# A change to a kernel

A Trainium2 kernel in Tile. Each change is traced through the code before it is run; then its result is given, and at the end why.

## The inputs

From the reference program:

~~~python
D_MODEL = 2048
BATCH = 1
SEQ = 256
DEPTH = 2
CTX_LEN = 256
GRID_W = 64
N_MIXERS = 3
RMS_EPS = 1e-6
F32 = jnp.float32
DN_DK = 128
DN_DV = 128
DN_HK = D_MODEL // 128
DN_HV = 2 * DN_HK
DN_QK = DN_HK * DN_DK
DN_VW = DN_HV * DN_DV
DN_CONV_CH = 2 * DN_QK + DN_VW
DN_CONV_K = 5
DN_CHUNK = 64
DN_PROJ = DN_CONV_CH + DN_VW + 4 * DN_HV
DA_DK = 128
DA_H = D_MODEL // (2 * DA_DK)
DA_QK = 2 * DA_H * DA_DK
DA_VW = DA_H * 2 * DA_DK
DA_PROJ = 2 * DA_QK + 2 * DA_VW
DA_BLOCK = 128
ROPE_THETA = 10000.0
NA_DH = 128
NA_H = D_MODEL // NA_DH
NA_W = NA_H * NA_DH
NA_PROJ = 4 * NA_W
NA_WR = 8
NA_WC = 16
kernel_name = 'hybrid_dit_deltanet_diffattn_natten'
_drawn_inputs = setup_inputs
def setup_inputs(seed: int = 0) -> dict:
    key = jax.random.key(seed)
    ks = iter(jax.random.split(key, 32))
    nrm = lambda shape, scale: jax.random.normal(next(ks), shape, F32) * scale
    n_dn = len(range(0, DEPTH, N_MIXERS))
    n_da = len(range(1, DEPTH, N_MIXERS))
    n_na = len(range(2, DEPTH, N_MIXERS))
    x = nrm((BATCH, SEQ, D_MODEL), 1.0)
    c = nrm((BATCH, D_MODEL), 1.0)
    ctx = nrm((BATCH, CTX_LEN, D_MODEL), 1.0)
    c_ctx = nrm((D_MODEL,), 1.0)
    norm_w = 1.0 + nrm((DEPTH, D_MODEL), 0.02)
    ada_w = nrm((DEPTH, D_MODEL, 3 * D_MODEL), D_MODEL ** -0.5)
    ada_b = nrm((DEPTH, 3 * D_MODEL), 0.02)
    dn_w_in = nrm((n_dn, D_MODEL, DN_PROJ), D_MODEL ** -0.5)
    dn_conv_w = nrm((n_dn, DN_CONV_CH, DN_CONV_K), DN_CONV_K ** -0.5)
    dn_a_log = jnp.log(jax.random.uniform(next(ks), (n_dn, 2, DN_HV), F32, 1.0, 16.0))
    dt = jnp.exp(jax.random.uniform(next(ks), (n_dn, 2, DN_HV), F32, math.log(1e-3), math.log(1e-1)))
    dn_dt_bias = dt + jnp.log(-jnp.expm1(-dt))
    dn_onorm_w = 1.0 + nrm((n_dn, DN_DV), 0.02)
    dn_w_out = nrm((n_dn, DN_VW, D_MODEL), DN_VW ** -0.5)
    da_w_in = nrm((n_da, D_MODEL, DA_PROJ), D_MODEL ** -0.5)
    da_lambda = nrm((n_da, 4, DA_DK), 0.1)
    da_subln_w = 1.0 + nrm((n_da, 2 * DA_DK), 0.02)
    da_w_out = nrm((n_da, DA_VW, D_MODEL), DA_VW ** -0.5)
    na_w_in = nrm((n_na, D_MODEL, NA_PROJ), D_MODEL ** -0.5)
    na_rpb = nrm((n_na, NA_H, 2 * NA_WR - 1, 2 * NA_WC - 1), 0.1)
    na_w_out = nrm((n_na, NA_W, D_MODEL), NA_W ** -0.5)
    final_norm_w = 1.0 + nrm((D_MODEL,), 0.02)
    return {'x': x, 'c': c, 'ctx': ctx, 'c_ctx': c_ctx,
            'norm_w': norm_w, 'ada_w': ada_w, 'ada_b': ada_b,
            'dn_w_in': dn_w_in, 'dn_conv_w': dn_conv_w, 'dn_a_log': dn_a_log, 'dn_dt_bias': dn_dt_bias,
            'dn_onorm_w': dn_onorm_w, 'dn_w_out': dn_w_out,
            'da_w_in': da_w_in, 'da_lambda': da_lambda, 'da_subln_w': da_subln_w, 'da_w_out': da_w_out,
            'na_w_in': na_w_in, 'na_rpb': na_rpb, 'na_w_out': na_w_out,
            'final_norm_w': final_norm_w}
def setup_inputs(seed=0):
    import zlib
    import numpy as np
    out = dict(_drawn_inputs(seed))
    spreads = {}
    factors = {'norm_w': 3.875,
     'dn_onorm_w': 5.545,
     'da_lambda': 7.695,
     'da_subln_w': 8.0,
     'final_norm_w': 2.876}
    for name, (base, spread) in spreads.items():
        noise = np.random.default_rng([zlib.crc32(name.encode()), seed]).standard_normal(out[name].shape)
        drawn = base * np.exp(spread * noise) if base else spread * noise
        out[name] = __import__('jax').numpy.asarray(drawn.astype(out[name].dtype))
    for name, factor in factors.items():
        out[name] = (out[name] * factor).astype(out[name].dtype)
    return out
~~~

## The kernel

This version passes the check below. Parts that the changes do not touch are left out, as marked.

~~~python
import math
from contextlib import ExitStack
import numpy as np
import concourse.bass as bass
import concourse.tile as tile
from concourse import mybir
from concourse._compat import with_exitstack
F32 = mybir.dt.float32
F32R = mybir.dt.float32r
F16 = mybir.dt.float16
BF16 = mybir.dt.bfloat16
AF = mybir.ActivationFunctionType
ALU = mybir.AluOpType
AX = mybir.AxisListType
PSUM = bass.MemoryType.PSUM
DRAM = bass.MemoryType.DRAM
P = 128
T = 512
NCH = 4
US = 129 * P
EPS = 1e-6
LAM_INIT = 0.8 - 0.6 * math.exp(-0.3)
ORDER = ((0, 1, 2, 3), (1, 0, 3, 2))
C_ID, C_ONE, C_TRI, C_GA, C_MAIN = 0, 128, 256, 512, 1024
# ... lines 25 to 49 left out
def body(ctx, tc, D, d, out):
    nc = tc.nc
    KT = D // P
    G = KT
    HV = 2 * KT
    NB = 4 * HV
    DAH = KT // 2
    NU = 2 * HV
    def pool(name, bufs=1, space=None, side=None, **kw):
        if space is not None:
            kw["space"] = space
        if side is not None:
            kw["side"] = side
        return tc.tile_pool(name=name, bufs=bufs, **kw)
# ... lines 64 to 66 left out
    def mm(o, l, r, start=True, stop=True):
        nc.tensor.matmul(o, l, r, start=start, stop=stop)
    cs = cst.tile([P, C_MAIN], F32, name="cs")
# ... lines 70 to 73 left out
    mhalf = cst.tile([P, 8], F32, name="mhalf")
    nc.vector.memset(mhalf, -0.5)
    def rsqrt_small(o, i, n, mul, eps, tag="rs_t"):
        tmp = cst.tile([P, 8], F32, name=tag, tag=tag, bufs=2)
        nc.vector.tensor_scalar(tmp[:, :n], i, mul, eps, ALU.mult, ALU.add)
        nc.gpsimd.tensor_tensor(o, tmp[:, :n], mhalf[:, :n], ALU.pow)
    def load_small(name, shape, src, pl=None):
        t = (pl or cst).tile(shape, F32, name=name)
        nc.sync.dma_start(t, src)
        return t
# ... lines 84 to 86 left out
    ab1 = cst.tile([P, 2, KT], F32, name="ab1")
    nc.vector.tensor_scalar(ab1, ab[:, :, KT:2 * KT], 1.0, None, ALU.add)
    abw = cst.tile([P, 2, KT], F32, name="abw")
    nc.vector.tensor_tensor(abw, ab1, nw, ALU.mult)
    shv = [cst.tile([P, KT, 2], F32, name=f"shv{l}") for l in range(2)]
    scv = [cst.tile([P, KT, 2], F32, name=f"scv{l}") for l in range(2)]
    gtv = [cst.tile([P, KT, 2], F32, name=f"gtv{l}") for l in range(2)]
    def raw_tile(src, nm):
        r = wp.tile([P, 512], F32, tag="raw", name=nm, bufs=4)
        n = src.shape[1]
        nc.sync.dma_start(r[:, :n], src)
        return r
    def ada_put(l, ct, ps, act=False):
        kind, k = divmod(ct, KT)
        o = (shv, scv, gtv)[kind][l][:, k, :]
        if act:
            sc, bi = (nw[:, l, k:k + 1], abw[:, l, k:k + 1]) if kind == 1 else (1.0, ab[:, l, ct:ct + 1])
            nc.scalar.activation(o, ps, AF.Identity, scale=sc, bias=bi)
        elif kind == 1:
            nc.vector.tensor_scalar(o, ps, ab1[:, l, k:k + 1], nw[:, l, k:k + 1], ALU.add, ALU.mult)
        else:
            nc.vector.tensor_scalar(o, ps, ab[:, l, ct:ct + 1], None, ALU.add)
    def ada_part(l, ct, q, cr, acc, NK):
        r = wp.tile([P, NK], F32, tag="ra", name=f"aw{l}_{ct}_{q}", bufs=2)
        nc.scalar.dma_start(r, d["adaw"][l, ct, :, q * NK:(q + 1) * NK])
        for s in range(2):
            pr = wp.tile([P, NK], F32, tag="rp", name=f"rp{l}_{ct}_{q}{s}", bufs=1)
            nc.gpsimd.tensor_tensor(pr, r, cr[:, s], ALU.mult)
            nc.scalar.activation(pr, pr, AF.Copy, accum_out=acc[:, s, q:q + 1])
    def ada_fin(l, ct, acc):
        m = cst.tile([P, 2], F32, name=f"am{l}_{ct}", tag="am", bufs=2)
        nc.vector.tensor_reduce(m, acc, AX.X, ALU.add)
        ada_put(l, ct, m)
    def ada_late(lcs):
        for _ in ada_pieces(lcs):
            pass
    def ada_pieces(lcs):
        NK = 256
        NQ = D // NK
        accs = {lc: cst.tile([P, 2, NQ], F32, name=f"al{lc[0]}_{lc[1]}", tag="al", bufs=5) for lc in lcs}
        for q in range(NQ):
            yield
            cr = wp.tile([P, 2, NK], F32, name=f"cr{lcs[0]}{q}", tag="cr", bufs=2)
            for s in range(2):
                nc.scalar.dma_start(cr[:, s], sc_d[s:s + 1, q * NK:(q + 1) * NK].to_broadcast([P, NK]))
            for lc in lcs:
                ada_part(*lc, q, cr, accs[lc], NK)
        for lc in lcs:
            ada_fin(*lc, accs[lc])
    def ada_load(l, pr, pl, tag, bufs):
        W = 8 * P
        for q in range(2 * D // W):
            r = pl.tile([P, W], F32, tag=tag, name=f"ar{l}_{pr}{q}", bufs=bufs)
            o = q * W % D
            nc.sync.dma_start(r, d["adaw"][l, 2 * pr + q * W // D, :, o:o + W])
            for k in range(W // 256):
                yield r[:, k * 256:(k + 1) * 256]
    def ada_pair(l, pr, rs, ps, pl):
        for kt, r in enumerate(rs):
            j = 32 * (kt % 4)
            mm(ps[j:j + 32, :256], sc2[:, kt, :], r, kt < 4, kt >= KT - 4)
        row = pl.tile([P, 256], F32, tag="arow", name=f"arow{l}_{pr}", bufs=1)
        nc.scalar.copy(row, ps[:, :256])
        for hf in range(2):
            mm(ps[:, 256 + 2 * hf:258 + 2 * hf], row[:, hf * P:(hf + 1) * P], sel4)
        for hf in range(2):
            ada_put(l, 2 * pr + hf, ps[:, 256 + 2 * hf:258 + 2 * hf], True)
    def split(hi, lo, src, lo_eng="pool"):
        nc.scalar.copy(hi, src)
        e = nc.gpsimd if lo_eng == "pool" else nc.vector
        e.tensor_tensor(lo, src, hi.bitcast(F32), ALU.subtract)
    dve_lo = [False]
    step_ = [256]
    def w_pieces(src, nm):
        n = src.shape[1]
        sub = 512
        ss = step_[0]
        for q in range(n // sub):
            r = raw_tile(src[:, q * sub:(q + 1) * sub], f"{nm}r{q}")
            for e in range(0, sub, ss):
                hi, lo = (wp.tile([P, ss], F32R, tag=f"w{x}", name=f"{nm}{x}{q}{e}", bufs=3) for x in ("hi", "lo"))
                split(hi, lo, r[:, e:e + ss], "dve" if dve_lo[0] and q % 2 == 0 else "pool")
                yield q * sub + e, ss, hi, lo
    def rstd_rows(acc, ntok, ptile, dg):
        nt = ntok // P
        ps = ptile()
        for i in range(nt):
            mm(ps[:, i:i + 1], acc[:, i * P:(i + 1) * P], ones[:, 0:1])
        rt = cst.tile([P, 4], F32, name="rr_t", bufs=2)
        rsqrt_small(rt[:, :nt], ps[:, :nt], nt, 1.0 / D, EPS)
        nc.vector.tensor_tensor(dg[:, :nt], ident.unsqueeze(1).to_broadcast([P, nt, P]),
                                rt[:, :nt].unsqueeze(2).to_broadcast([P, nt, P]), ALU.mult)
        ps2 = ptile()
        mm(ps2[:, :ntok], ones, dg[:, :nt].rearrange("p a b -> p (a b)"))
        return ps2[:, :ntok]
    def make_h(x, kt, rrow, l, hhi, hlo, tmp, eng):
        t = tmp.tile([P, T], F32, tag="mh", name=f"mh{l}_{kt}", bufs=2)
        for s, xs in enumerate(x):
            sl = slice(s * 256, (s + 1) * 256)
            eng.tensor_tensor(t[:, sl], xs, rrow[:, sl], ALU.mult)
            nc.scalar.activation(t[:, sl], t[:, sl], AF.Identity,
                                 bias=shv[l][:, kt, s:s + 1], scale=scv[l][:, kt, s:s + 1])
        nc.scalar.copy(hhi[:, kt, :], t)
        nc.vector.tensor_tensor(hlo(kt), t, hhi[:, kt, :].bitcast(F32), ALU.subtract)
    yd = dram.tile([HV, P, T], F32, name="yd")
    xs_d = dram.tile([KT, P, T], F32, name="xs_d")
    sc_d = dram.tile([2, D], F32, name="sc_d")
    mb_d = [dram.tile([8, US], F16, name=f"mb_d{i}") for i in range(2)]
    tu_d = [[dram.tile([8, US], F16, name=f"tu_d{i}{j}") for j in range(2)] for i in range(2)]
    gc_d = dram.tile([NCH, NU, P], F32, name="gc_d")
    hp = pool("hp", reuse_waits="tile")
    hpool = hp.__enter__()
    hhi = hpool.tile([P, KT, T], F32R, name="hhi")
    hlo = {}
    def hl(kt):
        if kt not in hlo:
            hlo[kt] = hpool.tile([P, T], F32R, tag="hlo", name=f"hlo{kt}", bufs=KT)
        return hlo[kt]
    psm_cm = pool("psm", space=PSUM, reuse_waits="tile")
    psm = psm_cm.__enter__()
    def pt_(tag, bufs):
        return psm.tile([P, T], F32, tag=tag, name=tag, bufs=bufs)
    pj = lambda: pt_("pj", 2)
    tr = lambda: pt_("tr", 1)
    iv = lambda: pt_("iv", 2)
    gq = lambda: pt_("gq", 1)
    def sb():
        return psm.tile([P, 2, 2, P], F32, tag="sb", name="sb", bufs=1)
    def so():
        return psm.tile([P, 2, 2, P], F32, tag="so", name="so", bufs=1)
    gp_cm = pool("gp", side="right")
    gp = gp_cm.__enter__()
    gct, eg, kd, egl, lnb = (gp.tile([P, NCH, 2, HV], F32, name=n) for n in ("gct", "eg", "kd", "egl", "lnb"))
    zt = gp.tile([P, P], F16, name="zt")
    nc.vector.memset(zt, 0.0)
    t0_cm = pool("t0", reuse_waits="tile")
    t0 = t0_cm.__enter__()
    HKT = KT // 2
    sc2 = t0.tile([P, KT, 32], F32, name="sc2")
    nc.vector.memset(sc2, 0.0)
    cth = t0.tile([P, KT, 2], F32, name="cth")
    nc.scalar.activation(cth, cT, AF.Tanh, scale=0.5)
    nc.vector.scalar_tensor_tensor(cth, cth, 1.0, cT, ALU.add, ALU.mult)
    nc.vector.tensor_scalar(sc2[:, :, 0:2], cth, 0.5, None, ALU.mult)
    sel4 = t0.tile([P, 2], F32, name="sel4")
    nc.vector.tensor_reduce(sel4, ident.rearrange("p (j s) -> p s j", s=32)[:, :2, :], AX.X, ALU.add)
    W2 = 2 * D // P
    rc = gp.tile([P, W2], F32, name="rc")
    nc.sync.dma_start(rc, d["crow"].rearrange("s (p i) -> (s p) i", i=W2))
    rth = t0.tile([P, W2], F32, name="rth")
    nc.scalar.activation(rth, rc, AF.Tanh, scale=0.5)
    nc.vector.scalar_tensor_tensor(rc, rth, 1.0, rc, ALU.add, ALU.mult)
    nc.vector.tensor_scalar(rc, rc, 0.5, None, ALU.mult)
    ta_cm = pool("ta", reuse_waits="tile")
    EARLY = [("ba", d["wba"], so()), ("k0", d["win"][0, 1], pj()), ("q0", d["win"][0, 0], pj())]
    if NB < P:
        EARLY = EARLY[1:]
    early = {n: (ps if len(ps.shape) == 2 else ps.rearrange("p a b i -> p (a b i)")) for n, _, ps in EARLY}
    hh = lambda kt: hhi[:, kt, :]
    SK = 2
    acc0 = t0.tile([P, T], F32, name="acc0")
    rrow0 = t0.tile([P, T], F32, name="rrow0")
    xt = [hpool.tile([P, T], F32, tag="hlo", name=f"xt{kt}", bufs=KT) for kt in range(KT)]
    ta = ta_cm.__enter__()
    with tc.high_priority():
        for kt in range(KT):
            nc.sync.dma_start(xt[kt], d["xT"][:, kt])
        nc.scalar.activation(acc0, xt[0], AF.Square)
        for kt in range(1, KT):
            sq = ta.tile([P, T], F32, tag="mh", name=f"sq{kt}", bufs=2)
            nc.scalar.activation(sq, xt[kt], AF.Square)
            nc.vector.tensor_tensor(acc0, acc0, sq, ALU.add)
        nc.scalar.copy(rrow0, rstd_rows(acc0, T, iv, ta.tile([P, 4, P], F32, name="rr_dg0")))
        np_ = 0
        for k0 in range(0, KT, SK):
            for kind in range(2):
                pr = kind * HKT + k0 // 2
                ada_pair(0, pr, ada_load(0, pr, ta, "ar", 8), (gq, tr)[np_ % 2](), ta)
                np_ += 1
            for kt in range(k0, k0 + 2):
                make_h((xt[kt][:, 0:256], xt[kt][:, 256:512]), kt, rrow0, 0, hhi, hl, ta, nc.gpsimd)
            for n, src, _ in EARLY:
                w = SK * P
                r = ta.tile([P, w], F32, tag="er", name=f"e{n}r{k0}", bufs=6)
                nc.sync.dma_start(r, src[:, k0 * P:k0 * P + w])
                hi = ta.tile([P, w], F32R, tag="eh", name=f"e{n}h{k0}", bufs=6)
                lo = ta.tile([P, w], F32R, tag="el", name=f"e{n}l{k0}", bufs=6)
                split(hi, lo, r)
                for k in range(SK):
# ... lines 276 to 280 left out
        ta_cm.__exit__(None, None, None)
        convw = load_small("convw", [P, 4 * KT, 5], d["convw"], gp)
        adt = load_small("adt", [P, 2, 2, HV],
                         d["adt"].to_broadcast([P, NB]).rearrange("p (k d h) -> p k d h", k=2, d=2), gp)
    t0_cm.__exit__(None, None, None)
    lv = cst.tile([P, 3, P], F32, name="lv")
    nc.sync.dma_start(lv, d["consts"][:, C_LV + 4 * P:C_LV + 7 * P].rearrange("p (l i) -> p l i", l=3))
    e16 = cst.tile([P, 16, 16], F32, name="e16")
# ... lines 289 to 293 left out
    onw_h = cst.tile([P, 1], F32, name="onw_h")
    nc.vector.tensor_scalar(onw_h, onw, 0.5, None, ALU.mult)
    sw_h = cst.tile([P, 2], F32, name="sw_h")
# ... lines 297 to 312 left out
    def gates(ps):
        sh = [P, NCH, 2, HV]
        HOME = dict(t1="at0", bt="at0", e1="at1", u1="at1", w1="at2", t0="at2", e0="O0", u0="O0", w0="O1", g="O1",
                    raw="x", be="x", beta="y", kt="y", baT="S", r0="kx", r1="ma", ea="gt_ea", z="at0")
        homes = {}
        def tl(name, shape):
            h = HOME[name]
            tag, bufs = h.rstrip("012"), {"a": 3, "O": 2}.get(h[0], 1)
            if len(shape) != 4 or shape[1] != NCH:
                return dl.tile(shape, F32, name="gt_" + name, tag=tag, bufs=bufs)
            if h not in homes:
                homes[h] = [dl.tile([P, 2] + sh[1:], F32, name="gt_" + h, tag=tag, bufs=bufs), 0]
            t, k = homes[h]
            homes[h][1] += 1
            return t[:, k]
        if ps is None:
# ... lines 329 to 332 left out
            bh = dl.tile([P, KT, P], F32R, name="bh", tag="th", bufs=2)
            bl = dl.tile([P, KT, P], F32R, name="bl", tag="th", bufs=2)
            split(bh, bl, z)
            ps = so().rearrange("p a b i -> p (a b i)")
            for kt in range(KT):
                mm(ps, bh[:, kt, :], hh(kt), kt == 0, False)
                mm(ps, bh[:, kt, :], hl(kt), False, False)
                mm(ps, bl[:, kt, :], hh(kt), False, kt == KT - 1)
        baT = tl("baT", [P, T])
        nc.vector.tensor_copy(baT, ps)
        pt = gq()
        for c in range(NCH):
            nc.tensor.transpose(pt[:, c * P:(c + 1) * P], baT[:, c * P:(c + 1) * P], ident)
        ba = pt.rearrange("p (c x) -> p c x", c=NCH)[:, :, :NB].rearrange("p c (d k h) -> p c d k h", d=2, k=2)
        n = NCH * 2 * HV
        fl = lambda a: a.rearrange("p c d h -> p (c d h)")
        wide = lambda a: a.unsqueeze(1).to_broadcast(sh)
        t2 = [tl(f"t{k}", sh) for k in range(2)]
        bt = tl("bt", sh)
        nc.vector.tensor_tensor(t2[1], ba[:, :, :, 1, :], wide(adt[:, 1]), ALU.add)
        nc.vector.tensor_copy(bt, ba[:, :, :, 0, :])
        ea = tl("ea", [P, 2, HV])
        nc.scalar.activation(ea, adt[:, 0], AF.Exp)
        nc.vector.tensor_scalar(ea, ea, -1.0, None, ALU.mult)
        def softplus(k):
            t, e, u, w = t2[k], tl(f"e{k}", sh), tl(f"u{k}", sh), tl(f"w{k}", sh)
            nc.scalar.activation(e, t, AF.Abs)
            nc.scalar.activation(e, e, AF.Exp, scale=-1.0)
            nc.vector.tensor_scalar(u, e, 2.0, None, ALU.add)
            nc.vector.reciprocal(w, u)
            nc.vector.tensor_tensor(u, e, w, ALU.mult)
            nc.vector.tensor_tensor(e, u, u, ALU.mult)
            nc.vector.tensor_scalar(w, e, 2.0 / 17.0, None, ALU.mult)
            for m in (15, 13, 11, 9, 7, 5, 3):
                nc.vector.scalar_tensor_tensor(fl(w), fl(w), 2.0 / m, fl(e), ALU.add, ALU.mult)
            nc.vector.scalar_tensor_tensor(fl(w), fl(w), 2.0, fl(u), ALU.add, ALU.mult)
            nc.vector.scalar_tensor_tensor(fl(w), fl(t), 0.0, fl(w), ALU.max, ALU.add)
            return w
        w = softplus(1)
        g = tl("g", sh)
        nc.vector.tensor_tensor(g, w, wide(ea), ALU.mult)
        tri = lambda dd: cs[:, C_TRI + dd * P:C_TRI + (dd + 1) * P]
        for a in range(2):
            p3 = (gq, tr)[a]()
            for c in range(2):
                for dd in range(2):
                    q = 2 * c + dd
                    mm(p3[:HV, q * P:(q + 1) * P], g[:, 2 * a + c, dd, :], tri(dd))
            r = tl(f"r{a}", [HV, 4, P])
            nc.scalar.copy(r.rearrange("p q i -> p (q i)"), p3[:HV])
            nc.sync.dma_start(gc_d[2 * a:2 * a + 2].rearrange("c (d h) i -> h (c d) i", d=2), r)
        p1 = so().rearrange("p a b i -> p (a b i)")
        p1v = p1[:, :n].rearrange("p (c d h) -> p c d h", c=NCH, d=2)
        for dd in range(2):
            for c in range(NCH):
                mm(p1v[:, c, dd, :], tri(dd), g[:, c, dd, :])
        mm(p1[:, n:2 * n], ones, fl(g))
        nc.vector.tensor_scalar(t2[0], bt, -1.0, None, ALU.mult)
        nc.vector.tensor_scalar(lnb, softplus(0), -1.0, None, ALU.mult)
        tc.keep_in_program_order(nc.scalar.activation(eg, p1v, AF.Exp))
        tc.keep_in_program_order(nc.scalar.dma_start(sc_d.rearrange("s (p i) -> (s p) i", i=W2), rc))
        nc.scalar.activation(egl, p1[:, n:2 * n].rearrange("p (c d h) -> p c d h", c=NCH, d=2), AF.Exp)
        raw = tl("raw", sh)
        nc.vector.tensor_copy(raw, p1v)
        nc.vector.tensor_tensor(gct, raw, lnb, ALU.subtract)
        e = tl("be", sh)
        nc.scalar.activation(e, bt, AF.Exp, scale=-1.0)
        nc.vector.tensor_scalar(e, e, 1.0, None, ALU.add)
        beta = tl("beta", sh)
        nc.vector.reciprocal(beta, e)
        t = tl("kt", sh)
        nc.vector.tensor_tensor(fl(t), p1[:, n:2 * n], fl(raw), ALU.subtract)
        nc.scalar.activation(t, t, AF.Exp)
        nc.vector.tensor_tensor(kd, t, beta, ALU.mult)
    gates(early.get("ba"))
    full = lambda a: a.rearrange("u (j i) -> j u i", i=P)[:P]
    diag = lambda a: bass.AP(tensor=a[:].tensor, offset=a[:].offset, ap=[[16 * P + 16, 64], [P, 16], [1, 16]])
    for i in range(2):
        for j in range(2):
            nc.sync.dma_start(full(tu_d[i][j]), zt.unsqueeze(1).to_broadcast([P, 8, P]))
    def conv_silu(ps, ci, nm):
        y = dl.tile([P, 2, 256], F32, tag="cy", name=f"cy{nm}", bufs=1)
        pv = ps.rearrange("p (s t) -> p s t", s=2)
        w = lambda k: convw[:, ci, k:k + 1]
        nc.scalar.activation(y, pv, AF.Copy, scale=w(2))
        for k in (0, 1, 3, 4):
            o = k - 2
            ys = slice(max(0, -o), 256 - max(0, o))
            xs = slice(max(0, o), 256 - max(0, -o))
            nc.vector.scalar_tensor_tensor(y[:, :, ys], pv[:, :, xs], w(k), y[:, :, ys], ALU.mult, ALU.add)
        yf = y.rearrange("p s t -> p (s t)")
        th = dl.tile([P, T], F32, tag="th", name=f"th{nm}", bufs=2)
        nc.scalar.activation(th, yf, AF.Tanh, scale=0.5)
        return yf, th
    def silu2(o, th, y):
        nc.vector.scalar_tensor_tensor(o, th, 1.0, y, ALU.add, ALU.mult)
    class Event:
        def __init__(self):
            self.at = None
    class Res:
        def __init__(self, n):
            self.free = n
    evs = {}
    def ev(*k):
        return evs.setdefault(k, Event())
    res = {k: Res(n) for k, n in dict(pj=2, th=2, kT=3, qT=3, v=3, sz0=2,
                                      sz1=2, gq=1, m=4, uf=8, at=3).items()}
    class Drive:
        def __init__(self):
            self.now = 0.0
            self.live = []
        def add(self, prio, gen, lat=0.0):
            self.live.append([prio, self.now + lat, gen, None])
        def set(self, *k, lat=0.0):
            ev(*k).at = self.now + lat
        def ok(self, x):
            w = x[3]
            if isinstance(w, Event):
                return w.at is not None and w.at <= self.now
            if isinstance(w, tuple):
                return res[w[0]].free >= w[1]
            return x[1] <= self.now
        def step(self, x):
            if isinstance(x[3], tuple):
                res[x[3][0]].free -= x[3][1]
            x[3] = None
            r = next(x[2], None)
            if r is None:
                self.live.remove(x)
            elif isinstance(r, Event) or isinstance(r[0], str):
                x[3] = r
            else:
                self.now += r[0]
                x[1] = self.now + r[1]
        def run(self):
            while self.live:
                rd = [x for x in self.live if self.ok(x)]
                if rd:
                    self.step(min(rd, key=lambda x: x[0]))
                    continue
                ts = [x[1] for x in self.live if x[3] is None]
                ts += [x[3].at for x in self.live if isinstance(x[3], Event) and x[3].at is not None]
                ts = [t for t in ts if t > self.now]
                assert ts, [(x[0], x[3]) for x in self.live]
                self.now = min(ts)
    dr = Drive()
    LX = 1.8
    def free(k, n=1, lat=0.0):
        if lat:
            dr.add(0, later(k, n), lat)
        else:
            res[k].free += n
    def later(k, n):
        res[k].free += n
        return
        yield
    def post_k(g, ps):
# ... lines 490 to 497 left out
        kT = dl.tile([P, NCH, P], F32, tag="kT", name=f"kT{g}", bufs=3)
        kt_ = dl.tile([P, NCH, P], F32, tag="ktok", name=f"ktok{g}", bufs=3)
        pt = tr()
        for c in range(NCH):
            nc.tensor.transpose(pt[:, c * P:(c + 1) * P], th[:, c * P:(c + 1) * P], ident)
        free("th")
        ssk = dl.tile([P, 4], F32, tag="ssk", name=f"ssk{g}", bufs=2)
        jk = dl.tile([P, P], F32, tag="jk", name=f"jk{g}", bufs=1)
        for c in range(NCH):
            nc.scalar.activation(jk, pt[:, c * P:(c + 1) * P], AF.Square, accum_out=ssk[:, c:c + 1])
        rk = dl.tile([P, 4], F32, tag="rk", name=f"rk{g}", bufs=2)
        rsqrt_small(rk, ssk, 4, 1.0, 4e-6)
        for c in range(NCH):
            nc.scalar.activation(kt_[:, c], pt[:, c * P:(c + 1) * P], AF.Copy, scale=rk[:, c:c + 1])
        yield 0.87, 6.0 * LX
        pt2 = tr()
        for c in range(NCH):
            nc.tensor.transpose(pt2[:, c * P:(c + 1) * P], kt_[:, c], ident)
        nc.vector.tensor_copy(kT, pt2.rearrange("p (c i) -> p c i", c=NCH))
        sts[g].update(kT=kT, ktok=kt_)
        yield 0.87, 1.5 * LX
        dr.set("kT", g)
    def post_q(g, ps):
# ... lines 521 to 523 left out
        qT = dl.tile([P, NCH, P], F32, tag="qT", name=f"qT{g}", bufs=3)
        rq = dl.tile([P, 4], F32, tag="rq", name=f"rq{g}", bufs=3)
# ... lines 526 to 534 left out
        pq = tr()
        for c in range(NCH):
            mm(pq[:, c:c + 1], q2[:, c * P:(c + 1) * P], ones[:, 0:1])
        free("th")
# ... lines 539 to 542 left out
    def post_z(g, h, ps):
        yield (f"sz{h}", 1)
        yield ("th", 1)
        z = dl.tile([P, T], F32, tag=f"sz{h}", name=f"sz{g}{h}", bufs=2)
        th = dl.tile([P, T], F32, tag="th", name=f"zth{g}{h}", bufs=2)
        nc.scalar.activation(th, ps, AF.Tanh, scale=0.5)
        silu2(z, th, ps)
        free("th")
        free("pj")
        sts[g].setdefault("sz", {})[h] = z
        dr.set("sz", g, h)
    def post_v(g, h, ps):
        if h == 0:
            yield ("v", 2)
            sts[g]["v"] = [dl.tile([P, 2, 2, P], F32, tag="v", name=f"v{g}{i}", bufs=3) for i in range(2)]
            dr.set("vt", g)
        else:
            yield ev("vt", g)
        yield ("th", 1)
        y, th = conv_silu(ps, 2 * KT + 2 * g + h, f"g{g}v{h}")
        silu2(th, th, y)
        free("pj")
        dr.set("conv", g, f"v{h}")
        yield 0.0, 8.0 * LX
        v = sts[g]["v"]
        pv = tr()
        for c in range(NCH):
            nc.tensor.transpose(pv[:, c * P:(c + 1) * P], th[:, c * P:(c + 1) * P], ident)
        free("th")
        pvv = pv.rearrange("p (c i) -> p c i", c=NCH)
        for i in range(2):
            nc.scalar.activation(v[i][:, :, h, :], pvv[:, 2 * i:2 * i + 2], AF.Copy, scale=0.5)
        yield 0.87, 2.0 * LX
        dr.set("v", g, h)
    def filler():
        seq = [("k", 0), ("q", 0), ("v0", 0), ("v1", 0), ("k", 1)]
        for g in range(G):
            seq += [("z0", g), ("z1", g), ("q", g + 1), ("v0", g + 1), ("v1", g + 1), ("k", g + 2)]
        for kind, g in seq:
            if g >= G:
                continue
            slot = dict(q=0, k=1, v0=2, v1=3, z0=4, z1=5)[kind]
            nm = f"g{g}{kind}"
            key = f"{kind[0]}{g}{kind[1:]}"
            if key in early:
                ps = early[key]
                res["pj"].free -= 1
            else:
                yield ("pj", 1)
                ps = pj()
                for off, step, hi, lo in w_pieces(d["win"][g, slot], nm):
                    for k in range(step // P):
                        kt = off // P + k
                        ks = slice(k * P, (k + 1) * P)
                        mm(ps, hi[:, ks], hh(kt), kt == 0, False)
                        mm(ps, hi[:, ks], hl(kt), False, False)
                        mm(ps, lo[:, ks], hh(kt), False, kt == KT - 1)
                        yield 0.65, 0.0
            post = dict(k=post_k, q=post_q).get(kind)
            dr.add(4, post(g, ps) if post else (post_z if kind[0] == "z" else post_v)(g, int(kind[1]), ps), 0.2)
    def quad(t):
        return t.rearrange("p (u i) -> p u i", u=4)
    def decay(g, c, s, tag):
        gr = dl.tile([P, 4, P], F32, tag=tag, name=f"{tag}{g}{c}", bufs=1)
        gsrc = gc_d[c].rearrange("(d h) i -> d h i", d=2)
        for dd in range(2):
            nc.sync.dma_start(gr[:, 2 * dd:2 * dd + 2, :],
                              gsrc[dd:dd + 1, 2 * g:2 * g + 2, :].rearrange("d h i -> d (h i)").to_broadcast([P, 2 * P])
                              .rearrange("p (h i) -> p h i", h=2))
        for u in range(4):
            dd, h = divmod(u, 2)
            j = 2 * g + h
            nc.vector.tensor_scalar(gr[:, u], gr[:, u], gct[:, c, dd, j:j + 1], lnb[:, c, dd, j:j + 1],
                                    ALU.subtract, ALU.min)
        nc.scalar.activation(gr, gr, AF.Exp)
        return gr
    def scaled(o, gr, pg, s, nm):
        gm = dl.tile([P, 2, P], F32, tag="gm", name=f"gm{s}{nm}", bufs=1)
        nc.vector.tensor_tensor(gm, pg.unsqueeze(1).to_broadcast([P, 2, P]), gam[:, s], ALU.mult)
        nc.vector.tensor_tensor(o.rearrange("p (d h) i -> p d h i", d=2), gr.rearrange("p (d h) i -> p d h i", d=2),
                                gm.unsqueeze(2).to_broadcast([P, 2, 2, P]), ALU.mult)
    def block_inv(g, half, m16):
        par = half
        nm = f"{g}{half}"
        nc.scalar.dma_start(full(mb_d[par]), m16.rearrange("p d c h i -> p (d c h) i"))
        bk = dl.tile([64, 16, 16], F16, tag="bk", name=f"bk{nm}", bufs=1)
        nc.sync.dma_start(bk, diag(mb_d[par]))
        X = dl.tile([64, 16, 16], F32, tag="bX", name=f"bX{nm}", bufs=1)
        Y = dl.tile([64, 16, 16], F32, tag="bY", name=f"bY{nm}", bufs=1)
        pr = dl.tile([64, 16, 16], F32, tag="bP", name=f"bP{nm}", bufs=1)
        TU = dl.tile([64, 2, 16, 16], F16, tag="bT", name=f"bT{nm}", bufs=1)
        nc.vector.tensor_scalar(X[:32], bk[:32].rearrange("p j i -> p i j"), -1.0, None, ALU.mult)
        nc.vector.tensor_scalar(X[32:], bk[32:], -1.0, None, ALU.mult)
        nc.scalar.copy(Y, e16[:64])
        for i in range(1, 16):
            nc.vector.tensor_tensor(pr[:, :i, :i], X[:, i, :i].unsqueeze(1).to_broadcast([64, i, i]),
                                    Y[:, :i, :i].rearrange("p j c -> p c j"), ALU.mult)
            nc.vector.tensor_reduce(Y[:, i, :i], pr[:, :i, :i], AX.X, ALU.add)
        for dd in range(2):
            ps_ = slice(32 * dd, 32 * dd + 32)
            nc.scalar.copy(TU[ps_, dd], Y[ps_])
            nc.scalar.copy(TU[ps_, 1 - dd], Y[ps_].rearrange("p j i -> p i j"))
        for j in range(2):
            nc.scalar.dma_start(diag(tu_d[par][j]), TU[:, j])
        return [tu_d[par][j].rearrange("(d c h) (j i) -> c j d h i", d=2, c=2, i=P) for j in range(2)]
    def stream_m():
        for g in range(G):
            yield ev("kT", g)
            kT = sts[g]["kT"]
            for half in range(2):
                yield ("m", 1)
                yield ("gq", 1)
                if g > 0:
                    for p in range(2):
                        yield ev("ld", g - 1, half, p)
                nm = f"{g}{half}"
                m16 = dl.tile([P, 2, 2, 2, P], F16, tag="m16", name=f"m16{nm}", bufs=4)
                ml = dl.tile([P, 2, 2, 2, P], BF16, tag="ml", name=f"ml{nm}", bufs=4)
                pg = gq()
                for k in range(2):
                    c = 2 * half + k
                    mm(pg[:, k * P:(k + 1) * P], kT[:, c], kT[:, c])
                for k in range(2):
                    c = 2 * half + k
                    gr = decay(g, c, 0, "grm")
                    ma = dl.tile([P, 4, P], F32, tag="ma", name=f"ma{g}{c}", bufs=1)
                    scaled(ma, gr, pg[:, k * P:(k + 1) * P], 0, f"{g}{c}")
                    nc.gpsimd.tensor_tensor(ma, ma, ident.unsqueeze(1).to_broadcast([P, 4, P]), ALU.add)
                    mv = ma.rearrange("p (d h) i -> p d h i", d=2)
                    nc.scalar.copy(m16[:, :, k], mv)
                    nc.gpsimd.tensor_tensor(ml[:, :, k], mv, m16[:, :, k], ALU.subtract)
                sts[g].setdefault("m", []).append((m16, ml))
                sts[g].setdefault("tu", []).append(block_inv(g, half, m16))
                dr.set("tu", g, half, lat=46)
                free("gq", 1, 14)
                yield 0.44, 12.0 * LX
    def stream_lev(p):
        for g in range(G):
            for half in range(2):
# ... lines 682 to 687 left out
                def t16(tag):
                    return dl.tile([P, 4, P], F16, tag=f"{tag}{p}", name=f"{tag}{g}{c}", bufs=1)
                lvb = lambda n: lv[:, n - 4].unsqueeze(1).to_broadcast([P, 4, P])
                Tm, U = t16("T"), t16("U")
                for dst, src in ((Tm, tu[0]), (U, tu[1])):
# ... lines 693 to 696 left out
                for n in range(4, 7):
# ... lines 698 to 701 left out
                    R = t16("R")
# ... lines 703 to 707 left out
                    if last:
                        uf = dl.tile([P, 4, P], F16, tag="uf", name=f"uf{g}{c}", bufs=8)
# ... lines 710 to 722 left out
    def stream_at():
        for g in range(G):
# ... lines 725 to 730 left out
            for half in range(2):
# ... lines 732 to 737 left out
                for k in range(2):
                    c = 2 * half + k
                    gr = decay(g, c, 1, "gra")
                    at = dl.tile([P, 4, P], F32, tag="at", name=f"at{g}{c}", bufs=3)
                    scaled(at, gr, pg[:, k * P:(k + 1) * P], 1, f"{g}{c}")
                    st["at"][c] = at
                dr.set("at", g, half, lat=8.0 * LX)
                free("gq", 1, 14)
                yield 0.44, 8.0 * LX
    def stream_b():
        if "k1" in early:
            yield ev("conv", 1, "k")
        for g in range(G):
# ... lines 751 to 753 left out
            S = dl.tile([P, 2, 2, P], F32, tag="S", name=f"S{g}", bufs=1)
            for half in range(2):
                for k in range(2):
                    yield ev("uf", g, 2 * half + k)
                O = dl.tile([P, 2, 2, P], F32, tag="O", name=f"O{g}{half}", bufs=2)
# ... lines 759 to 767 left out
    def steps_b(g, t, half, st, S, O):
# ... lines 769 to 775 left out
        DH = [(dd, h) for dd in range(2) for h in range(2)]
        def vec(tag, dt=F32):
            return dl.tile([P, 2, 2, P], dt, tag=tag, name=f"{tag}{g}{t}", bufs=1)
        if t < 3:
            kx = vec("kx")
            for dd in range(2):
                nc.gpsimd.tensor_tensor(kx[:, dd], ktok[:, cd[dd]].unsqueeze(1).to_broadcast([P, 2, P]),
                                        kd[:, cd[dd], dd, 2 * g:2 * g + 2].unsqueeze(2).to_broadcast([P, 2, P]),
                                        ALU.mult)
        if t > 0:
# ... lines 786 to 789 left out
            for dd, h in DH:
                nc.vector.scalar_tensor_tensor(y[:, dd, h], b[:, dd, h], col(eg, dd, h), v[:, cd[dd] % 2, h],
                                               ALU.mult, ALU.subtract)
        else:
            y = v
        yb = vec("yb", BF16)
        nc.scalar.copy(fl(yb), fl(y))
        if t > 0:
# ... lines 798 to 800 left out
            for dd, h in DH:
                c = cd[dd] % 2
                if t == 2:
                    nc.scalar.activation(O[:, c, h], o1[:, c, h], AF.Copy, scale=col(eg, dd, h))
                else:
                    nc.vector.scalar_tensor_tensor(O[:, c, h], o1[:, c, h], col(eg, dd, h), O[:, c, h],
                                                   ALU.mult, ALU.add)
            yield 1.7, 2.6 * LX
# ... lines 809 to 811 left out
        for dd, h in DH:
# ... lines 813 to 817 left out
        for dd, h in DH:
            mm(b[:, dd, h], m16[:, dd, cd[dd] % 2, h], x0[:, dd, h], True, False)
            mm(b[:, dd, h], ml[:, dd, cd[dd] % 2, h], x0[:, dd, h], False, True)
        rb = vec("yb", BF16)
        nc.vector.tensor_tensor(fl(rb), fl(y), fl(b), ALU.subtract)
        yield 0.43, 1.8 * LX
        b = sb()
        for dd, h in DH:
# ... lines 826 to 829 left out
        if t < 3:
# ... lines 831 to 835 left out
            else:
                for dd, h in DH:
                    nc.vector.scalar_tensor_tensor(S[:, dd, h], S[:, dd, h], col(egl, dd, h), b[:, dd, h],
                                                   ALU.mult, ALU.subtract)
        if t % 2 == 0:
            yield ev("at", g, half)
        at = st["at"]
        o0 = so()
        for dd, h in DH:
# ... lines 845 to 847 left out
        else:
            nc.vector.tensor_tensor(fl(O), fl(O), fl(o0), ALU.subtract)
        yield (1.74 if t < 3 else 0.87), (2.2 if 0 < t < 3 else 1.0) * LX
    def chain_fin(g, half, O):
# ... lines 852 to 857 left out
        ss = dl.tile([P, 2, 2], F32, tag="ss", name=f"ss{g}{c0}", bufs=2)
        jk = dl.tile([P, P], F32, tag="jk", name=f"jko{g}{c0}", bufs=1)
        for c in range(2):
            for h in range(2):
                nc.scalar.activation(jk, O[:, c, h], AF.Square, scale=rq[:, c0 + c:c0 + c + 1],
                                     accum_out=ss[:, c, h:h + 1])
        f = dl.tile([P, 2, 2], F32, tag="f", name=f"f{g}{c0}", bufs=2)
        rsqrt_small(f.rearrange("p a b -> p (a b)"), ss.rearrange("p a b -> p (a b)"), 4, 1.0 / P, EPS, "rs_f")
        nc.vector.tensor_tensor(f, f, rq[:, c0:c0 + 2].unsqueeze(2).to_broadcast([P, 2, 2]), ALU.mult)
        for c in range(2):
            for h in range(2):
                nc.scalar.activation(O[:, c, h], O[:, c, h], AF.Copy, scale=f[:, c, h:h + 1])
        yield 0.0, 18
        pt = so()
# ... lines 872 to 883 left out
    def stream_ada(lcs, dt):
        for i in range(0, len(lcs), 4):
            for _ in ada_pieces(lcs[i:i + 4]):
                yield 0.0, dt
    NM_ = 24 * KT // 16
# ... lines 889 to 891 left out
    def spread(lcs, i, n, b):
        bs = [lcs[k:k + b] for k in range(0, len(lcs), b)]
        for k, x in enumerate(bs):
            if k * n // len(bs) == i:
                ada_late(x)
# ... lines 897 to 906 left out
    HH = HV // 2
    ya_cm = pool("ya")
    ya = ya_cm.__enter__()
    class Heads:
        def __init__(self, lo):
            self.lo, self.got = lo, {}
        def __getitem__(self, i):
            if i not in self.got:
                rs = raw_tile(yd[self.lo + i], f"yr{self.lo + i}")
                hi, l = (ya.tile([P, T], F32R, tag=f"y{x}{i}", name=f"y{x}{self.lo + i}") for x in "hl")
                split(hi, l, rs, "dve")
                self.got[i] = hi, l
            return self.got[i]
    def wout_tile(ps, src, nm, ys, n, first, last):
        cnt = 0
        tot = src.shape[1] // P
        for off, step, hi, lo in w_pieces(src, nm):
            for k in range(step // P):
                yh, yl = ys[off // P + k]
                ks = slice(k * P, (k + 1) * P)
                st_, sp_ = first and cnt == 0, last and cnt == tot - 1
                mm(ps[:, :n], hi[:, ks], yh, st_, False)
                mm(ps[:, :n], hi[:, ks], yl, False, False)
                mm(ps[:, :n], lo[:, ks], yh, False, sp_)
                cnt += 1
# ... lines 932 to 934 left out
    for ct in range(KT):
        ps = pj()
        wout_tile(ps, d["wout"][0, ct], f"woA{ct}", yA, T, True, True)
        x = dl.tile([P, T], F32, tag="th", name=f"xb{ct}", bufs=2)
# ... lines 939 to 948 left out
    xl = xlp.tile([P, KT, 256], F32, name="xl")
    xc_cm = pool("xcp", side="right")
    xcp = xc_cm.__enter__()
    xc = xcp.tile([P, KT, 256], F32, name="xc")
    acc1 = xcp.tile([P, T], F32, name="acc1")
    yB = Heads(HH)
    for ct in range(KT):
# ... lines 956 to 959 left out
        for s, xx in enumerate((xc, xl)):
# ... lines 961 to 964 left out
            else:
                sq = xcp.tile([P, 256], F32, tag="sq1", name=f"sq{ct}{s}", bufs=2)
# ... lines 967 to 973 left out
    hhi2 = h2.tile([P, KT, T], F32R, name="hhi2")
    hlo2 = h2.tile([P, KT, T], F32R, name="hlo2")
    hal = lambda kt: hlo2[:, kt, :]
    rrow1 = xcp.tile([P, T], F32, name="rrow1")
    nc.scalar.copy(rrow1, rstd_rows(acc1, T, tr, xcp.tile([P, 4, P], F32, name="rr_dg1")))
# ... lines 979 to 986 left out
    def pl(tag, bufs):
        return psl.tile([P, T], F32, tag=tag, name=tag, bufs=bufs)
    plm = pl("sm", 1)
    lp = cst.tile([P, 2], F32, name="lp")
# ... lines 991 to 993 left out
    le = cst.tile([P, 2], F32, name="le")
    nc.scalar.activation(le, plm[:, :2], AF.Exp)
    nlam = cst.tile([P, 1], F32, name="nlam")
    nc.vector.tensor_tensor(nlam, le[:, 1:2], le[:, 0:1], ALU.subtract)
    nc.vector.tensor_scalar(nlam, nlam, LAM_INIT, None, ALU.subtract)
    yh2 = l1.tile([P, KT, 256], F32R, name="yh2")
    yl2 = l1.tile([P, KT, 256], F32R, name="yl2")
    cl = l1.tile([P, C_E16 - C_COS], F32, name="cl")
# ... lines 1002 to 1007 left out
    NP_ = KT // 4
    def rope(ps, sl, nm):
        o = l1.tile([P, 256], F32, tag="ro", name=f"ro{nm}", bufs=2)
        tt = l1.tile([P, 256], F32, tag="rt", name=f"rt{nm}", bufs=2)
        for q in range(4):
            a, b = slice(32 * q, 32 * q + 32), slice(32 * (q ^ 1), 32 * (q ^ 1) + 32)
            nc.vector.tensor_tensor(tt[a], ps[b, sl], sinT[b], ALU.mult)
        nc.vector.tensor_tensor(o, ps[:, sl], cosT, ALU.mult)
        nc.vector.tensor_tensor(o, o, tt, ALU.add)
        return o
    def mm3(o, a, b, start=True, stop=True):
        mm(o, a[0], b[0], start, False)
        mm(o, a[0], b[1], False, False)
        mm(o, a[1], b[0], False, stop)
    def pair(shape, tag, nm, bufs):
        return [l1.tile(shape, F32R, tag=tag + x, name=nm + x, bufs=bufs) for x in "hl"]
    for p in range(NP_):
# ... lines 1025 to 1036 left out
        for hd in range(2):
# ... lines 1038 to 1040 left out
            sg = l1.tile([P, 2, 256], F32, tag="sg", name=f"sg{dh}", bufs=2)
# ... lines 1042 to 1051 left out
            for j in range(2):
                ps = project(d["daw"][2, 2 * dh + j], f"dg{dh}{j}", hlh, hll, 256, pl("pj", 4))
                th = l1.tile([P, 256], F32, tag="lth", name=f"lth{dh}{j}", bufs=2)
                nc.scalar.activation(th, ps[:, :256], AF.Tanh, scale=0.5)
                nc.vector.scalar_tensor_tensor(sg[:, j], th, 1.0, ps[:, :256], ALU.add, ALU.mult)
            on = []
            for qt in range(2):
                es = l1.tile([P, 2], F32, tag="es", name=f"es{dh}{qt}", bufs=2)
                pe = []
                for j in range(2):
                    pS = pl("at", 3)
                    mm3(pS, [x[:, qt * P:(qt + 1) * P] for x in qT[j]], kT[j])
                    mx = l1.tile([P, 1], F32, tag="mx", name=f"mx{dh}{qt}{j}", bufs=2)
                    nc.vector.tensor_reduce(mx, pS, AX.X, ALU.max)
                    nc.vector.tensor_scalar(mx, mx, -(P ** -0.5), None, ALU.mult)
                    e = l1.tile([P, T], F32, tag="pe", name=f"pe{dh}{qt}{j}", bufs=3)
                    nc.scalar.activation(e, pS, AF.Exp, bias=mx, scale=P ** -0.5, accum_out=es[:, j:j + 1])
                    pe.append(e)
                rc = l1.tile([P, 2], F32, tag="rc", name=f"rc{dh}{qt}", bufs=2)
                nc.vector.reciprocal(rc, es)
                nc.vector.tensor_tensor(rc[:, 1:2], rc[:, 1:2], nlam, ALU.mult)
                nc.scalar.activation(pe[1], pe[1], AF.Copy, scale=rc[:, 1:2])
                nc.vector.scalar_tensor_tensor(pe[0], pe[0], rc[:, 0:1], pe[1], ALU.mult, ALU.add)
                pT = pl("at", 3)
# ... lines 1076 to 1083 left out
                jk = l1.tile([P, 256], F32, tag="ljk", name=f"ljk{dh}{qt}", bufs=1)
                ss = l1.tile([P, 1], F32, tag="lss", name=f"lss{dh}{qt}", bufs=2)
                nc.scalar.activation(jk, po[:, :256], AF.Square, accum_out=ss)
                f = l1.tile([P, 1], F32, tag="lf", name=f"lf{dh}{qt}", bufs=2)
                rsqrt_small(f, ss, 1, 1.0 / 256, 1e-5)
                o = l1.tile([P, 256], F32, tag="lo", name=f"lo{dh}{qt}", bufs=2)
                nc.scalar.activation(o, po[:, :256], AF.Copy, scale=f)
                on.append(o)
            pT = pl("at", 3).rearrange("p (j q i) -> p j q i", j=2, q=2)
# ... lines 1093 to 1095 left out
            for j in range(2):
                y = l1.tile([P, 256], F32, tag="ly", name=f"ly{dh}{j}", bufs=2)
# ... lines 1098 to 1101 left out
    accf = l1.tile([P, 256], F32, name="accf")
    for ct in range(KT):
# ... lines 1104 to 1108 left out
        else:
            sq = l1.tile([P, 256], F32, tag="lth", name=f"sqf{ct}", bufs=2)
# ... lines 1111 to 1113 left out
    rrf = l1.tile([P, 256], F32, name="rrf")
    nc.scalar.copy(rrf, rstd_rows(accf, 256, lambda: pl("sm", 1),
                                  l1.tile([P, 4, P], F32, tag="pe", name="rr_dg2", bufs=3)))
    OQ = max(1, KT // 8)
    for i, q in enumerate(range(0, KT, OQ)):
        eng = nc.gpsimd if i % 3 == 1 else nc.vector
        xo = xl[:, q:q + OQ]
        eng.tensor_tensor(xo, xo, rrf.unsqueeze(1).to_broadcast([P, OQ, 256]), ALU.mult)
        nc.sync.dma_start(out[:, q:q + OQ, :], xo)
    psl_cm.__exit__(None, None, None)
# ... lines 1124 to 1126 left out
def layout(inp):
    c_ = np.ascontiguousarray
    x = inp["x"][0]
    D = x.shape[1]
    KT = D // P
    HV = 2 * KT
# ... lines 1133 to 1143 left out
    a["lam"] = c_(inp["da_lambda"][0].T)
    a["adt"] = c_(np.stack([inp["dn_a_log"][0], inp["dn_dt_bias"][0]], 0).reshape(1, 4 * HV))
    def wtiles(w):
        k, n = w.shape
        return c_(w.reshape(k // P, P, n // P, P).transpose(2, 1, 0, 3).reshape(n // P, P, k))
# ... lines 1149 to 1157 left out
    a["win"] = win
    a["wba"] = c_(wi[:, 6 * D:].reshape(KT, P, 4 * HV).transpose(1, 0, 2).reshape(P, KT * 4 * HV))
    wo = inp["dn_w_out"][0]
    a["wout"] = np.stack([wtiles(wo[:D]), wtiles(wo[D:])], 0)
# ... lines 1162 to 1168 left out
def build(nc, arrays, D):
    d = {n: nc.dram_tensor(f"in_{n}_dram", a.shape, mybir.dt.from_np(a.dtype), kind="ExternalInput").ap()
         for n, a in arrays.items()}
    out = nc.dram_tensor("out_0_dram", (P, D // P, 256), F32, kind="ExternalOutput").ap()
    with tile.TileContext(nc, schedule_with_timeline_sim=True) as tc:
        body(tc, D, d, out)
def kernel(**inputs):
    import concourse.bacc as bacc
    from concourse.bass_utils import run_bass_kernel_spmd
    inp = {k: np.asarray(v) for k, v in inputs.items()}
    arrays, D = layout(inp)
    nc = bacc.Bacc("TRN2", target_bir_lowering=False, num_devices=1)
    build(nc, arrays, D)
    r = run_bass_kernel_spmd(nc, [{f"in_{n}_dram": a for n, a in arrays.items()}], core_ids=[0])
    o = r.results[0]["out_0_dram"]
    return np.ascontiguousarray(o.transpose(1, 0, 2).reshape(D, 256).T)[None]
~~~

## The check

Each version is built for the chip and then run in the instruction-level simulator with its race detector on. The run must end, and the outputs must be finite and agree with the reference within bounds. A version can fail by a data race, a semaphore race, a deadlock, NaN or inf, wrong values, a read of memory that it has not written, or a refusal by the build. The simulator fills memory that was never written with NaN and refuses most reads of bytes that still belong to an earlier tile. Tile gives a tile its slot at its first write; tiles of one tag take their slots in the order in which the code first writes them, while other ready work may be reordered; a deadlock over slots is found when the kernel is built. The race detector takes semaphore waits and drains, with what follows from them, as order. Queue order serves between TensorE's matmuls and transposes, except in the row-tile case below; on another engine it does not order a compute instruction's write after an earlier compute instruction's read, whatever the distance. It also counts as data races, when nothing orders them, two engines on one PSUM bank and 32-partition quadrant, reads included; two matmuls from different row tiles of one tiling mode into one bank and quadrant; and two Pool instructions in which different Q7 cores both read or both write the same 16 partitions, the cores being counted from each operand's start partition. A wait on an engine's compute instruction covers its earlier compute instructions. Most reads of SBUF or PSUM bytes last written under another tensor's name are refused, padding included.

## Change 1, to the kernel above

~~~diff
--- before.py
+++ after.py
@@ -394,7 +394,7 @@
         nc.scalar.activation(egl, p1[:, n:2 * n].rearrange("p (c d h) -> p c d h", c=NCH, d=2), AF.Exp)
         raw = tl("raw", sh)
         nc.vector.tensor_copy(raw, p1v)
-        nc.vector.tensor_tensor(gct, raw, lnb, ALU.subtract)
+        nc.vector.tensor_tensor(gct, lnb, raw, ALU.subtract)
         e = tl("be", sh)
         nc.scalar.activation(e, bt, AF.Exp, scale=-1.0)
         nc.vector.tensor_scalar(e, e, 1.0, None, ALU.add)
@@ -612,15 +612,14 @@
         for u in range(4):
             dd, h = divmod(u, 2)
             j = 2 * g + h
-            nc.vector.tensor_scalar(gr[:, u], gr[:, u], gct[:, c, dd, j:j + 1], lnb[:, c, dd, j:j + 1],
-                                    ALU.subtract, ALU.min)
-        nc.scalar.activation(gr, gr, AF.Exp)
+            nc.scalar.activation(gr[:, u], gr[:, u], AF.Exp, bias=gct[:, c, dd, j:j + 1])
         return gr
     def scaled(o, gr, pg, s, nm):
         gm = dl.tile([P, 2, P], F32, tag="gm", name=f"gm{s}{nm}", bufs=1)
         nc.vector.tensor_tensor(gm, pg.unsqueeze(1).to_broadcast([P, 2, P]), gam[:, s], ALU.mult)
-        nc.vector.tensor_tensor(o.rearrange("p (d h) i -> p d h i", d=2), gr.rearrange("p (d h) i -> p d h i", d=2),
-                                gm.unsqueeze(2).to_broadcast([P, 2, 2, P]), ALU.mult)
+        for dd in range(2):
+            nc.vector.scalar_tensor_tensor(o[:, 2 * dd:2 * dd + 2], gr[:, 2 * dd:2 * dd + 2], 1.0,
+                                           gm[:, dd].unsqueeze(1).to_broadcast([P, 2, P]), ALU.min, ALU.mult)
     def block_inv(g, half, m16):
         par = half
         nm = f"{g}{half}"
~~~

### Trace

1. The hunks, in order.
 - `gates`: `gct` becomes `lnb - raw` instead of `raw - lnb`. It is the same tile, [P, NCH, 2, HV], and the same DVE op with its operands swapped.
 - `decay`: four DVE `tensor_scalar` (subtract, then min with `lnb`) and one whole-tile Exp become four ScalarE Exp, each on `gr[:, u]` [128,128] with bias `gct[:, c, dd, j:j+1]`. Tags `grm` and `gra` keep bufs=1.
 - `scaled`: one 4-D multiply becomes two `scalar_tensor_tensor` (min 1.0, then mult) on [128,2,128] halves.

2. Sign of `gct`. The old exponent was `gr - (raw - lnb)` = gr - raw + lnb, capped at lnb. The new one is Exp(1.0*gr + bias) with bias = lnb - raw, which is the same sum before the cap. In the printed lines `gct` is read only in `decay`. Parts of `steps_b` and `stream_at` are left out; what is printed there uses `eg`, `egl` and `kd`. The sign is consistent.

3. Indices. For u=0, dd=0, h=0, j=2g; for u=1, j=2g+1; for u=3, dd=1, h=1, j=2g+1. `gr[:, 2*dd:2*dd+2]` was loaded from heads 2g and 2g+1 of direction dd, so each slab meets its own column. The bias is [P,1] fp32 in SBUF, and the Trainium skill's ScalarE page allows per-partition pointer operands. Legal.

4. `scaled` shapes. `gm[:, dd]` is [128,128]; unsqueezed and broadcast it is [128,2,128], matching `gr[:, 0:2]` and `o[:, 0:2]` for dd=0, and 2:4 for dd=1. The old form broadcast gm[:, d] over h, which is the same product. Both SBUF inputs start at partition 0, so no quadrant mismatch arises. The order is (gr min 1.0) * gm.

5. Dependencies. Is any ordering lost by removing the DVE stage? The two DMAs write halves of `gr`; Exp now reads them directly, and the DVE reads follow Exp. These are plain tile accesses, for which Tile emits the waits. With bufs=1 the next `grm` DMA waits for the release, which covers both `scalar_tensor_tensor` readers. No new tag or tile appears, so slot order is unchanged. No PSUM access is added: `pg` is still read only by the `gm` multiply.

6. Unmasked entries. There gc at the later position is at most gc at the earlier one, so gr - raw <= 0 up to fp32 rounding, and Exp gives at most about beta < 1. The cap of 1.0 replaces a cap of beta. On the diagonal only the rounding difference between two matmul sums survives, a few ulp of a value in the hundreds or thousands, which is about 1e-4 to 1e-3. This does not threaten the values.

7. Masked entries. There gr - raw is positive. How large can it be? g is -exp(a_log)*softplus(a + dt_bias), and exp(a_log) lies in 1 to 16. `norm_w` is scaled by 3.875, so with the adaptive scale h has an rms near 4.5, and a has about that spread, since the weights have scale D^-0.5. dt_bias lies roughly between -7 and -2.2. The mean softplus is then roughly 0.4 to 0.5. Over 128 positions with a factor near 8, the cumulative gate reaches about 400, and more for strong heads. fp32 Exp overflows above about 88.7.

8. What the old code did there: `ALU.subtract, ALU.min` capped the exponent at lnb < 0 before `AF.Exp`, so Exp never exceeded 1. The new Exp is uncapped, and `gr[:, u]` holds +inf over much of the masked triangle for most heads, on the first `decay(0, 0, 0, "grm")`.

9. Does the inf reach a result? `ALU.min` with 1.0 turns inf into 1.0 before the multiply, so inf*0 is not formed. `gam` is built in left-out lines of `make_consts`; a causal mask would zero those entries. By arithmetic the final outputs stay finite and close to the reference.

10. An infinite tile is nevertheless written to SBUF by ScalarE and read by VectorE. The printed check requires finite outputs and names NaN or inf as a failure, and an inf on the way falls in that class. The Trainium skill does not say whether the simulator stops at an intermediate inf; this is the open point.

11. Weighing. Order, slots, shapes and algebra close. The one certain abnormality is the overflow in `nc.scalar.activation(gr[:, u], gr[:, u], AF.Exp, ...)`, met in the first chunk on every schedule. The forecast is a failure by inf on the way; if intermediate infinities are tolerated, the `ALU.min` with 1.0 would save the version.

Verdict before the run: it produces NaN or inf (chance of passing: 40 in 100).

### Result

The version produced NaN or inf.

~~~text
NonfiniteError: dt.float32@grm00_1590_set:[[512, 128], [1, 128]]_acted has 5655 nonfinite elements, 34.515380859375%
~~~

## Trying a fix

Steps 7, 8 and 10 found it: `grm00` is the tile of `decay(0, 0, 0, "grm")`, the pattern `[[512, 128], [1, 128]]` one slab `gr[:, u]`, and 5655 of its 16384 Exp results overflow. The exponent must be capped before `AF.Exp`; `ALU.min` in `scaled` comes too late.

~~~diff
--- before.py
+++ after.py
@@ -395,5 +395,5 @@
         raw = tl("raw", sh)
         nc.vector.tensor_copy(raw, p1v)
-        nc.vector.tensor_tensor(gct, lnb, raw, ALU.subtract)
+        nc.vector.tensor_tensor(gct, raw, lnb, ALU.subtract)
         e = tl("be", sh)
         nc.scalar.activation(e, bt, AF.Exp, scale=-1.0)
@@ -613,5 +613,6 @@
             dd, h = divmod(u, 2)
             j = 2 * g + h
-            nc.scalar.activation(gr[:, u], gr[:, u], AF.Exp, bias=gct[:, c, dd, j:j + 1])
+            nc.scalar.activation(gr[:, u], gr[:, u], AF.Relu, scale=-1.0, bias=gct[:, c, dd, j:j + 1])
+        nc.scalar.activation(gr, gr, AF.Exp, scale=-1.0)
         return gr
     def scaled(o, gr, pg, s, nm):
~~~

Relu forms max(gct - gr, 0) with `gct` = raw - lnb, so the negated Exp equals exp(min(gr - raw + lnb, 0)), at most 1, still on ScalarE. The sign of `gct` returns because Relu needs the negated exponent. Masked entries now reach 1 instead of beta, which relies on `gam` likely holding zeros there. The extra ScalarE pass reuses the same tile and adds no slot; a changed schedule is the lesser risk. Chance of passing: 88 in 100.

The patched version passed the check.

The run confirms that a cap before Exp removes the nonfinite tile and that the values agree; the patched version was not run on a chip. The patch gives up the change's sign of `gct` and its single Exp per slab, adding a Relu for each slab, but the exponent work stays on ScalarE. The `ALU.min` with 1.0 in `scaled` is now redundant. That `gam` zeroes the masked entries remains a guess at left-out lines.

## Why change 1 failed

The deciding rule, that a nonfinite activation result is refused, comes from the message (`_acted`). In the passing kernel `ALU.subtract, ALU.min` held the exponent at or below `lnb`, which is negative, before Exp ran, so the tile stayed finite over the masked side too.

On a chip the later min with 1.0 should turn an infinity into 1.0 before the product, which equals the repair's value, so likely only the checker objects; this is arithmetic, not run.

The trace in hindsight. Step 8 decided it, with the magnitude from step 7: 128 positions times 0.4 to 0.5 times 8 gives about 400 to 500, above 88.7. Step 9 leaned on the left-out `gam` lines for the mask, and "for most heads" in step 8 was a guess that one block cannot settle. The open doubt of step 10 is settled for this Exp: the simulator stops at an infinity that the activation forms on the way, although a later min would remove it.

To carry over. When a clamp moves from before an Exp to after it, bound the unclamped exponent over the masked entries too, since the intermediate tile itself must stay finite under this check.
